# A change to a kernel

A Trainium2 kernel in Tile. Each change is traced through the code before it is run; then its result is given, and at the end why.

## The inputs

From the reference program:

~~~python
D_MODEL = 1024
BATCH = 1
SEQ = 512
DEPTH = 2
GRID_W = 64
CTX_LEN = 256
HEAD_DIM = 64
H_ATT = 6
H_KV = 2
H_RET = 4
H_SSD = 6
SSD_GROUPS = 2
SSD_STATE = 128
SSD_CONV = 5
D_ATT = H_ATT * HEAD_DIM
D_KV = H_KV * HEAD_DIM
D_RET = H_RET * HEAD_DIM
D_SSD = H_SSD * HEAD_DIM
D_XBC = D_SSD + 2 * SSD_GROUPS * SSD_STATE
D_MIX = D_ATT + D_RET + D_SSD
D_FF = 4 * D_MODEL
IN_SPLITS = (D_ATT, D_KV, D_KV, D_RET, D_RET, D_RET, D_RET, D_SSD, D_XBC, 2 * H_SSD)
D_IN = sum(IN_SPLITS)
Q_BLOCK = 128
CHUNK = 128
ROPE_THETA = 10000.0
EPS = 1e-6
F32 = jnp.float32
kernel_name = 'hybrid_parallel_heads_dit_block'
_first_inputs = setup_inputs
_narrow_inputs = setup_inputs
~~~

The reference program's inputs, by name, type and shape:

~~~text
x: float32 [1, 512, 1024]
c: float32 [1, 1024]
ctx: float32 [1, 256, 1024]
c_ctx: float32 [1024]
w_mod: float32 [2, 1024, 6144]
b_mod: float32 [2, 6144]
norm_g: float32 [2, 4, 1024]
w_in: float32 [2, 1024, 2956]
w_out: float32 [2, 1024, 1024]
q_norm_g: float32 [2, 64]
k_norm_g: float32 [2, 64]
ret_decay_logit: float32 [2, 2, 4]
ret_gn_g: float32 [2, 256]
ret_gn_b: float32 [2, 256]
ssd_conv_w: float32 [2, 5, 896]
ssd_conv_b: float32 [2, 896]
ssd_dt_bias: float32 [2, 2, 6]
ssd_a_log: float32 [2, 2, 6]
ssd_d: float32 [2, 6]
ssd_norm_g: float32 [2, 384]
w_ff1: float32 [2, 1024, 4096]
w_ff2: float32 [2, 4096, 1024]
~~~

## The kernel

This version passes the check below. Parts that the changes do not touch are left out, as marked.

~~~python
from contextlib import ExitStack
import numpy as np
import concourse.bass as bass
import concourse.tile as tile
from concourse import mybir
from concourse._compat import with_exitstack
F32 = mybir.dt.float32
F32R = mybir.dt.float32r
F16 = mybir.dt.float16
I32 = mybir.dt.int32
BF16 = mybir.dt.bfloat16
AF = mybir.ActivationFunctionType
ALU = mybir.AluOpType
AX = mybir.AxisListType
PSUM = bass.MemoryType.PSUM
DRAM = bass.MemoryType.DRAM
D = 1024
SEQ = 512
CTX = 256
TOK = SEQ + CTX
DEPTH = 2
KC = D // 128
FF = 4 * D
GRID_W = 64
THETA = 10000.0
EPS = 1e-6
C_ID, C_TU, C_TL, C_COS, C_SIN, C_END = 0, 128, 256, 384, 640, 896
STRIP = 1152
QA, KA, VA, QR, KR, VR, GR, Z0, XBC, DT0 = 0, 384, 512, 640, 896, 1152, 1408, 1664, 2048, 2944
R_B, R_G, R_CW, R_CB, R_SG, R_END = 0, 48, 80, 115, 122, 125
P_QG, P_KG, P_DTB, P_AL, P_RD, P_SD, P_END = 0, 64, 128, 140, 152, 160, 166
# ... lines 32 to 50 left out
def bc(ap, axis, n):
    a = ap.unsqueeze(axis)
    shape = list(a.shape)
    shape[axis] = n
    return a.broadcast_to(shape)
# ... lines 56 to 85 left out
):
    nc = tc.nc
    V, S, G, T = nc.vector, nc.scalar, nc.gpsimd, nc.tensor
    def dump(name, ap):
        if dbg is not None and name in dbg:
            nc.sync.dma_start(dbg[name], ap)
    cp = ctx.enter_context(tc.tile_pool(name="cp", bufs=1))
    sm = ctx.enter_context(tc.tile_pool(name="sm", bufs=2))
    wp = ctx.enter_context(tc.tile_pool(name="wp", bufs=1))
    pp = ctx.enter_context(tc.tile_pool(name="pp", bufs=2, space=PSUM))
    dp = ctx.enter_context(tc.tile_pool(name="dp", bufs=1, space=DRAM))
    def pA(shape, name):
        return pp.tile(shape, F32, tag="pa", name=name)
    def pB(shape, name):
        return pp.tile(shape, F32, tag="pb", name=name)
    def pC(shape, name):
        return pp.tile(shape, F32, tag="pc", name=name)
    cst = cp.tile([128, C_END], F32, name="cst")
    nc.sync.dma_start(cst, cst_d)
    ident = cst[:, C_ID : C_ID + 128]
    triu = cst[:, C_TU : C_TU + 128]
    tril = cst[:, C_TL : C_TL + 128]
    cosv = cst[:, C_COS : C_COS + 256].rearrange("p (t d) -> p t d", t=4)
    sinv = cst[:, C_SIN : C_SIN + 256].rearrange("p (t d) -> p t d", t=4)
    strip = cp.tile([128, STRIP], F16, name="strip")
    nc.sync.dma_start(strip, strip_d)
    ones = cp.tile([128, 1], F32, name="ones")
    G.memset(ones, 1.0)
    zero = cp.tile([1, 2], BF16, name="zero")
    G.memset(zero, 0.0)
    onehot = cp.tile([128, 12], F32R, name="onehot")
    V.tensor_tensor(onehot, cst[:, C_ID : C_ID + 12], cst[:, C_ID + 32 : C_ID + 44], ALU.add)
    def transpose(o, i):
        T.transpose(o, i, ident[: i.shape[0], : i.shape[0]])
    def rsqrt(y, xin, n):
        h = sm.tile([128, n], F32, tag="rq_h", name="rq_h")
        t = sm.tile([128, n], F32, tag="rq_t", name="rq_t")
        i = sm.tile([128, n], I32, tag="rq_i", name="rq_i")
        V.tensor_single_scalar(i, xin.bitcast(I32), 1, ALU.arith_shift_right)
        V.tensor_scalar(y.bitcast(I32), i, -1.0, float(0x5F3759DF), ALU.mult, ALU.add)
        V.tensor_scalar(h, xin, -0.5, None, ALU.mult)
        for _ in range(3):
            if n == 1:
                V.scalar_tensor_tensor(t, y, h, y, ALU.mult, ALU.mult)
            else:
                V.tensor_tensor(t, y, y, ALU.mult)
                V.tensor_tensor(t, t, h, ALU.mult)
            V.scalar_tensor_tensor(y, t, 1.5, y, ALU.add, ALU.mult)
    def softplus(y, xin, n):
        e = sm.tile([128, n], F32, tag="sp_e", name="sp_e", bufs=1)
        s = sm.tile([128, n], F32, tag="sp_s", name="sp_s", bufs=1)
        q = sm.tile([128, n], F32, tag="sp_q", name="sp_q", bufs=1)
        V.scalar_tensor_tensor(e, xin, -1.0, xin, ALU.mult, ALU.min)
        S.activation(e, e, AF.Exp)
        V.tensor_scalar(s, e, 2.0, None, ALU.add)
        V.reciprocal(s, s)
        V.tensor_tensor(s, s, e, ALU.mult)
        V.tensor_tensor(q, s, s, ALU.mult)
        V.tensor_scalar(e, q, 2.0 / 17, 2.0 / 15, ALU.mult, ALU.add)
        for k in (13, 11, 9, 7, 5, 3, 1):
            V.tensor_tensor(e, e, q, ALU.mult)
            V.tensor_scalar(e, e, 2.0 / k, None, ALU.add)
        V.tensor_tensor(e, e, s, ALU.mult)
        V.scalar_tensor_tensor(y, xin, 0.0, e, ALU.max, ALU.add)
    def wraw(src, shape, name):
        r = wp.tile([128, 1024], F32, tag="wr", name=f"wr_{name}", bufs=3)
        v = r[:, : shape[1] * shape[2]].rearrange("p (a b) -> p a b", a=shape[1])
        for s_ap, c0, n0 in src:
            nc.sync.dma_start(v[:, :, c0 : c0 + n0], s_ap)
        return v
    def wunit(src, shape, name, lo_eng=None, pool=None):
        h = (pool or wp).tile([128, 2048], F32R, tag="wh", name=f"wh_{name}", bufs=1 if pool else 3)
        l = (pool or wp).tile([128, 2048], F32R, tag="wl", name=f"wl_{name}", bufs=1 if pool else 3)
        A, n = shape[1], shape[2]
        hv = h[:, : A * n].rearrange("p (a b) -> p a b", a=A)
        lv = l[:, : A * n].rearrange("p (a b) -> p a b", a=A)
        step = A if A * n <= 1024 else A // 2
        for a0 in range(0, A, step):
            r = wraw(src(a0, step), (128, step, n), f"{name}_{a0}")
            S.activation(hv[:, a0 : a0 + step], r, AF.Copy)
            (lo_eng or V).tensor_tensor(lv[:, a0 : a0 + step], r, hv[:, a0 : a0 + step].bitcast(F32), ALU.subtract)
        return hv, lv
    def wcols(w, k0, cols):
        return lambda a0, an: [(krows(w, k0 + a0, an, c, n), o, n) for c, o, n in cols]
    def krows(w, k0, kn, c0, cn):
        return w[k0 * 128 : (k0 + kn) * 128, c0 : c0 + cn].rearrange("(k p) n -> p k n", p=128)
    crow = sm.tile([16, 128], F32, tag="crow", name="crow", bufs=1)
    nc.sync.dma_start(crow[0:8], c[0].rearrange("(k p) -> k p", p=128))
    nc.sync.dma_start(crow[8:16], c_ctx.rearrange("(k p) -> k p", p=128))
    cps = pC([128, 16], "cps")
    transpose(cps, crow)
    craw = sm.tile([128, 16], F32, tag="craw", name="craw")
    cth = sm.tile([128, 16], F32, tag="cth", name="cth")
    S.activation(craw, cps, AF.Copy, scale=0.5)
    S.activation(cth, craw, AF.Tanh)
    csil = cp.tile([128, KC, 2], F32, name="csil")
    V.scalar_tensor_tensor(csil.rearrange("p k v -> p v k"), cth.rearrange("p (v k) -> p v k", v=2), 1.0,
                           craw.rearrange("p (v k) -> p v k", v=2), ALU.add, ALU.mult)
    chl = cp.tile([128, KC, 4], F32R, name="chl")
    V.tensor_copy(chl[:, :, 0:4:2], csil)
    V.tensor_tensor(chl[:, :, 1:4:2], csil, chl[:, :, 0:4:2].bitcast(F32), ALU.subtract)
    grow = [dp.tile([2, 2, D], F32, name=f"grow{l}") for l in range(DEPTH)]
    pcol = [cp.tile([128, R_END], F32, name=f"pcol{l}") for l in range(DEPTH)]
    abc = [cp.tile([128, 4, KC, 2], F32, name=f"abc{l}") for l in range(DEPTH)]
    def load_pcol(l):
        r = sm.tile([R_END, 128], F32, tag="prow", name=f"prow{l}", bufs=1)
        v = lambda ap: ap.rearrange("(k p) -> k p", p=128)
        for r0, n, ap in (
            (R_B, 48, b_mod[l]),
            (R_G, 32, norm_g[l].rearrange("a b -> (a b)")),
            (R_CB, 7, conv_b[l]),
            (R_SG, 3, ssd_norm_g[l]),
        ):
            nc.sync.dma_start(r[r0 : r0 + n], v(ap))
        nc.sync.dma_start(r[R_CW : R_CW + 35], conv_w[l].rearrange("s (k p) -> (s k) p", p=128))
        q = pC([128, R_END], f"pps{l}")
        transpose(q, r)
        S.activation(pcol[l], q, AF.Copy)
        V.tensor_scalar(pcol[l][:, R_CW : R_CB + 7], pcol[l][:, R_CW : R_CB + 7], 0.5, None, ALU.mult)
    def mod_cols(l, sec, q, nrow):
        which = sec // 2
        k0 = 4 * (sec % 2)
        o = pC([128, 4, nrow], f"mps{l}_{sec}")
        for k in range(4):
            transpose(o[:, k, :], q[:, k * 128 : (k + 1) * 128])
        t = sm.tile([128, 2, 4], F32, tag="mc_t", name=f"mc{l}_{sec}")
        tk = t.rearrange("p s k -> p k s")
        boff = R_B + 4 * sec
        bcol = bc(pcol[l][:, boff : boff + 4], 2, 2)
        if nrow == 2:
            V.tensor_tensor(tk, o, bcol, ALU.add)
        else:
            u = sm.tile([128, 4, 4], F32, tag="mc_u", name=f"mu{l}_{sec}")
            S.activation(u, o, AF.Copy)
            V.tensor_tensor(tk, u[:, :, 0:4:2], u[:, :, 1:4:2], ALU.add)
            V.tensor_tensor(tk, tk, bcol, ALU.add)
        g0 = R_G + {0: 0, 1: 0, 2: 8, 3: 0, 4: 16, 5: 24}[which] + k0
        gcol = pcol[l][:, g0 : g0 + 4]
        if which in (0, 3):
            V.tensor_copy(abc[l][:, 1 if which == 0 else 3, k0 : k0 + 4, :], tk)
        elif which in (1, 4):
            V.scalar_tensor_tensor(abc[l][:, 0 if which == 1 else 2, k0 : k0 + 4, :], tk, 1.0, bc(gcol, 2, 2),
                                   ALU.add, ALU.mult)
        else:
            V.tensor_tensor(t, t, bc(gcol, 1, 2), ALU.mult)
            o = pC([8, 128], f"gps{l}_{sec}")
            transpose(o, t.rearrange("p s k -> p (s k)"))
            r = sm.tile([8, 128], F32, tag="grow", name=f"grow{l}_{sec}")
            S.activation(r, o, AF.Copy)
            for st in range(2):
                dst = grow[l][which // 3, st, k0 * 128 : (k0 + 4) * 128]
                nc.sync.dma_start(dst.rearrange("(k p) -> k p", p=128), r[4 * st : 4 * st + 4])
    def mod_exact(l, sec, raw):
        q = pB([2, 512], f"mq{l}_{sec}")
        for k in range(KC):
            v = raw(f"m{l}_{sec}_{k}")
            nc.sync.dma_start(v, w_mod[l, k * 128 : (k + 1) * 128, sec * 512 : (sec + 1) * 512])
            T.matmul(q, csil[:, k, :], v, start=k == 0, stop=k == KC - 1)
            yield
        r = sm.tile([4, 512], F32, tag="mrow", name=f"mr{l}_{sec}", bufs=1)
        S.activation(r[0:2], q, AF.Copy)
        mod_cols(l, sec, r[0:2], 2)
    def mod_split(l, sec, pool=None):
        q = pB([4, 512], f"mq{l}_{sec}")
        for u in range(4):
            if pool is None:
                if u % 2 == 0:
                    hu, lu = wunit(wcols(w_mod[l], 2 * u, [(sec * 512, 0, 512)]), (128, 4, 512), f"m{l}_{sec}_{u}", G)
                h, lo = hu[:, 2 * (u % 2) : 2 * (u % 2) + 2], lu[:, 2 * (u % 2) : 2 * (u % 2) + 2]
            else:
                h = pool.tile([128, 2, 512], F32R, tag="mh", name=f"mh{l}_{sec}_{u}")
                lo = pool.tile([128, 2, 512], F32R, tag="ml", name=f"ml{l}_{sec}_{u}")
                r = wraw(wcols(w_mod[l], 0, [(sec * 512, 0, 512)])(2 * u, 2), (128, 2, 512), f"m{l}_{sec}_{u}")
                S.activation(h, r, AF.Copy)
                V.tensor_tensor(lo, r, h.bitcast(F32), ALU.subtract)
            for k in range(2):
                for w in (h, lo):
                    T.matmul(q, chl[:, 2 * u + k, :], w[:, k, :], start=(u == 0 and k == 0 and w is h),
                             stop=(u == 3 and k == 1 and w is lo))
            if u < 3:
                yield
        r = sm.tile([4, 512], F32, tag="mrow", name=f"mr{l}_{sec}", bufs=1)
        S.activation(r, q, AF.Copy)
        mod_cols(l, sec, r, 4)
        yield
    def gate_row(pool, l, which, stream):
        g = pool.tile([128, D], F32, tag="gate", name=f"gr{l}{which}{stream}")
        nc.sync.dma_start(g, grow[l][which, stream].partition_broadcast(128))
        return g
    def norm_stat(src, junk):
        ss = sm.tile([128, 1], F32, tag="nss", name="nss")
        rs = sm.tile([128, 1], F32, tag="nrs", name="nrs")
        S.activation(junk, src, AF.Square, accum_out=ss)
        V.tensor_scalar(ss, ss, 1.0 / D, EPS, ALU.mult, ALU.add)
        rsqrt(rs, ss, 1)
        return rs
    def modulate(q, xv, tt, l, which, hT, lo_eng=None):
        st = 0 if tt < 4 else 1
        for k in range(KC):
            A = abc[l][:, 2 * which, k, st : st + 1]
            B = abc[l][:, 2 * which + 1, k, st : st + 1]
            if k >= KC // 2:
                S.activation(xv[:, k, :], q[:, k, :], AF.Identity, bias=B, scale=A)
            else:
                V.tensor_scalar(xv[:, k, :], q[:, k, :], A, B, ALU.mult, ALU.add)
        hi, lo = hT
        S.activation(hi[:, tt], xv, AF.Copy)
        (lo_eng or V).tensor_tensor(lo[:, tt], xv, hi[:, tt].bitcast(F32), ALU.subtract)
    def norm_tile(src, xh, tt, l, which, hT, lo_eng=None):
        rs = norm_stat(src, xh)
        S.activation(xh, src, AF.Copy, scale=rs)
        q = pA([128, KC, 128], "nps")
        for k in range(KC):
            transpose(q[:, k, :], xh[:, k * 128 : (k + 1) * 128])
        modulate(q, xh.rearrange("p (k t) -> p k t", k=KC), tt, l, which, hT, lo_eng)
    def mm3(o, a, b, first, last):
        T.matmul(o, a[0], b[0], start=first, stop=False)
        T.matmul(o, a[0], b[1], start=False, stop=False)
        T.matmul(o, a[1], b[0], start=False, stop=last)
    xmid = [dp.tile([TOK, D], F32, name=f"xmid{l}") for l in range(DEPTH)]
    xend = dp.tile([TOK, D], F32, name="xend")
    def rows(ap, tt):
        return ap[tt * 128 : (tt + 1) * 128, :]
    def x_in(l, tt):
        if l == 0:
            return rows(x[0], tt) if tt < 4 else rows(xctx[0], tt - 4)
        return rows(xend, tt)
    def tiles(pool, name, n=6):
        return (pool.tile([128, n, KC, 128], F32R, tag="bigh", name=f"{name}_h"),
                pool.tile([128, n, KC, 128], F32R, tag="bigl", name=f"{name}_l"))
    def big(pool, name, ntok=TOK):
        return (pool.tile([128, KC, ntok], F32R, tag="bigh", name=f"{name}_h"),
                pool.tile([128, KC, ntok], F32R, tag="bigl", name=f"{name}_l"))
    def mixers(l, mp, hT, alloc_mix):
        wc = l < DEPTH - 1
        NQ = 6 if wc else 4
        NT = NQ * 128
        t3 = lambda shape, name, dt=F32: mp.tile(shape, dt, tag="t3", name=f"{name}{l}", bufs=4)
        u3 = lambda shape, name, dt=F32: mp.tile(shape, dt, tag="u3", name=f"{name}{l}", bufs=6)
        n9 = lambda shape, name, dt=F32: mp.tile(shape, dt, tag="n9", name=f"{name}{l}", bufs=2)
        m6 = lambda shape, name, dt=F32: mp.tile(shape, dt, tag="m6", name=f"{name}{l}", bufs=3)
        s1 = lambda shape, name, dt=F32: mp.tile(shape, dt, tag="s1", name=f"{name}{l}", bufs=3)
        par = pars[l]
        qad = dp.tile([TOK, 384], F32, name=f"qad{l}")
        kad = dp.tile([TOK, 128], F32, name=f"kad{l}")
        vad = dp.tile([TOK, 128], F32, name=f"vad{l}")
        qrd = dp.tile([TOK, 256], F32, name=f"qrd{l}")
        krd = dp.tile([TOK, 256], F32, name=f"krd{l}")
        vrd = dp.tile([TOK, 256], F32, name=f"vrd{l}")
        sgd = dp.tile([TOK, 256], F32, name=f"sgd{l}")
        szd = dp.tile([TOK, 384], F32, name=f"szd{l}")
        ssdd = dp.tile([TOK, 384], F32, name=f"ssdd{l}")
        attd = dp.tile([384, TOK], F32, name=f"attd{l}")
        tv = lambda d, n=6: d[0 : n * 128].rearrange("(t p) c -> p t c", p=128)
        v3 = lambda ap: ap.rearrange("p (h d) -> p h d", d=64)
        v4 = lambda ap: ap.rearrange("p (h x d) -> p h x d", x=2, d=32)
        hh, hl = hT
        def tm_group(name, n, cols, nt, consume, banks=(pB,)):
            us = [wunit(wcols(w_in[l], 4 * u, cols), (128, 4, n), f"{name}{l}{u}") for u in range(2)]
            for tt in range(nt):
                q = banks[tt % len(banks)]([128, 512], f"{name}p{l}{tt}")
                for k in range(KC):
                    mm3(q[:, :n], (hh[:, tt, k, :], hl[:, tt, k, :]),
                        (us[k // 4][0][:, k % 4, :], us[k // 4][1][:, k % 4, :]), k == 0, k == KC - 1)
                consume(tt, q)
                yield
        def run(gen, n=99):
            for _ in range(n):
                if next(gen, 0) == 0:
                    break
        def stage(n, name):
            return mp.tile([128, 512], F32, tag="st", name=f"st_{name}{l}", bufs=3)[:, :n]
        def rope(st, t, nh):
            t2 = s1([128, 384], "rp")[:, : nh * 64]
            sv = sinv[:, t].rearrange("p (x d) -> p x d", x=2)
            G.tensor_tensor(v4(t2)[:, :, :, 0:16], v4(st)[:, :, :, 16:32], bc(sv[:, :, 0:16], 1, nh), ALU.mult)
            G.tensor_tensor(v4(t2)[:, :, :, 16:32], v4(st)[:, :, :, 0:16], bc(sv[:, :, 16:32], 1, nh), ALU.mult)
            G.tensor_tensor(v3(st), v3(st), bc(cosv[:, t], 1, nh), ALU.mult)
            G.tensor_tensor(st, st, t2, ALU.add)
        def qk_norm(q, st, t, nh, goff, ms=None):
            n = nh * 64
            late = ms is not None
            if not late:
                ms = sm.tile([128, 8], F32, tag="qk_m", name="qk_m")[:, :nh]
                rs = sm.tile([128, 8], F32, tag="qk_r", name="qk_r")[:, :nh]
            sq = s1([128, 384], "sq")[:, :n]
            S.activation(sq, q, AF.Square)
            S.activation(st, q, AF.Copy)
            V.tensor_reduce(ms, v3(sq), AX.X, ALU.add)
            G.tensor_tensor(v3(st), v3(st), bc(par[:, goff : goff + 64], 1, nh), ALU.mult)
            if t < 4:
                rope(st, t, nh)
            if not late:
                V.tensor_scalar(ms, ms, 1.0 / 64, EPS, ALU.mult, ALU.add)
                rsqrt(rs, ms, nh)
                G.tensor_tensor(v3(st), v3(st), bc(rs, 2, 64), ALU.mult)
        dtr = mp.tile([128, 6, 12], F32, tag="dtr", name=f"dtr{l}")
        def c_kv(t, q):
            st = stage(256, f"kv{t}")
            V.tensor_tensor(dtr[:, t, :], q[:, 256:268], par[:, P_DTB : P_DTB + 12], ALU.add)
            S.activation(st[:, 128:256], q[:, 128:256], AF.Copy)
            qk_norm(q[:, 0:128], st[:, 0:128], t, 2, P_KG)
            nc.sync.dma_start(tv(kad)[:, t, :], st[:, 0:128])
            nc.sync.dma_start(tv(vad)[:, t, :], st[:, 128:256])
        run(tm_group("kv", 268, [(KA, 0, 256), (DT0, 256, 12)], 6, c_kv, (pB, pC)))
        def mod_secs(*secs):
            if l == 0:
                for s in secs:
                    yield from mod_split(0, s)
        def chain(*gens):
            for g in gens:
                yield from g
        mods_gen = mod_secs(*range(4, 10))
        dtv = mp.tile([128, 6, 12], F32, tag="dtv", name=f"dtv{l}")
        la = mp.tile([128, 6, 12], F32, tag="la", name=f"la{l}")
        fcol = mp.tile([128, 6, 64], F32, tag="fcol", name=f"fcol{l}")
        wst = mp.tile([128, 6, 12], F32, tag="wst", name=f"wst{l}")
        dec = mp.tile([128, 6, 12], F32, tag="dec", name=f"dec{l}")
        expf = mp.tile([128, 6, 12], F32, tag="expf", name=f"expf{l}")
        ncol = mp.tile([128, 6, 12], F32, tag="ncol", name=f"ncol{l}")
        frow = u3([128, TOK], "frow", F32R)
        def decays():
            softplus(dtv.rearrange("p a b -> p (a b)"), dtr.rearrange("p a b -> p (a b)"), 72)
            ea = sm.tile([128, 12], F32, tag="ea", name=f"ea{l}")
            S.activation(ea, par[:, P_AL : P_AL + 12], AF.Exp)
            V.scalar_tensor_tensor(la, dtv, -1.0, bc(ea, 1, 6), ALU.mult, ALU.mult)
            lav = la.rearrange("p a b -> p (a b)")
            G.memset(fcol, 0.0)
            q = pC([128, 3, 72], f"cum{l}")
            T.matmul(q[:, 0], triu, lav, start=True, stop=True)
            T.matmul(q[:, 1], tril, lav, start=True, stop=True)
            T.matmul(q[:, 2], ones.broadcast_to([128, 128]), lav, start=True, stop=True)
            qc6 = q.rearrange("p x (a b) -> p x a b", a=6)
            for o in (0, 32):
                S.activation(fcol[:, :, o : o + 6], qc6[:, 0, :, 0:6], AF.Copy)
                S.activation(fcol[:, :, o + 6 : o + 12], qc6[:, 1, :, 6:12], AF.Copy)
            S.activation(dec, qc6[:, 2], AF.Exp)
            S.activation(expf, fcol[:, :, 0:12], AF.Exp)
            V.tensor_tensor(wst, qc6[:, 2], fcol[:, :, 0:12], ALU.subtract)
            S.activation(wst, wst, AF.Exp)
            V.tensor_tensor(wst, wst, dtv, ALU.mult)
            V.tensor_scalar(ncol, fcol[:, :, 0:12], -1.0, None, ALU.mult)
            G.memset(frow[64:128].bitcast(F32), 0.0)
            q = pA([64, TOK], f"frp{l}")
            for t in range(6):
# ... lines 431 to 433 left out
        BT, CT = {}, {}
# ... lines 435 to 438 left out
        def conv_chunk(j):
            on = wc or j < 5
            h, lo = cwu[j]
            cin = t3([128, 776], "cin")
# ... lines 443 to 487 left out
        def ssd_mask(g):
            q = pA([128, 6, 128], f"G{l}{g}")
            for t in range(NQ):
                T.matmul(q[:, t, :], BT[g][:, tcol(t) : tcol(t) + 128], CT[g][:, tcol(t) : tcol(t) + 128], start=True, stop=True)
            gfb[g] = m6([128, 2, 6, 128], f"gfb{g}")
            V.tensor_tensor(gfb[g][:, 0, :NQ], q[:, :NQ], bc(triu, 1, NQ), ALU.mult)
            V.tensor_tensor(gfb[g][:, 1, :NQ], q[:, :NQ], gfb[g][:, 0, :NQ], ALU.subtract)
        mats = {}
        def ssd_head_a(h):
# ... lines 497 to 499 left out
            for d in range(2):
# ... lines 501 to 504 left out
                T.matmul(qv[:, 0:512], oh, frow[:, 0:512], start=True, stop=True)
                if wc:
                    T.matmul(qv[:, 512:768], oh, frow[:, 512:768], start=True, stop=True)
                for t in range(NQ):
# ... lines 509 to 519 left out
        def ssd_head_b(h):
            o = 64 * (h % 2)
            xc = slice((h // 2) * 128, (h // 2 + 1) * 128)
            for t0, t1 in ((0, 4), (4, 6))[: 2 if wc else 1]:
                q = pC([128, t1 - t0, 128], f"yi{l}{h}{t0}")
                for t in range(t0, t1):
                    T.matmul(q[:, t - t0, :], mats[h][:, t, :], xs_tok[:, t, xc], start=True, stop=True)
                yv = y_tok[:, t0:t1, h * 64 : (h + 1) * 64]
                V.tensor_tensor(yv, yv, q[:, :, o : o + 64], ALU.add)
        sst = [mp.tile([128, 6, 64], F32, tag=f"S{d}", name=f"S{l}{d}") for d in range(2)]
        orders = ([4, 5, 0, 1, 2, 3], [5, 4, 3, 2, 1, 0])
        def ssd_state(i):
            for d in range(2):
# ... lines 533 to 536 left out
                if i < 5:
                    vw = s1([128, 6, 64], "vw")
                    G.tensor_tensor(vw, v3(xs_tok[:, t]), bc(wst[:, t, hs], 2, 64), ALU.mult)
                if i > 0 and (wc or t < 4):
                    q = pC([128, 6, 64], f"in{l}{d}{i}")
                    for g in range(2):
# ... lines 543 to 559 left out
        qss = mp.tile([128, 6, 6], F32, tag="qss", name=f"qss{l}")
        qrs = mp.tile([128, 6, 6], F32, tag="qrs", name=f"qrs{l}")
        G.memset(qss, 1.0)
        def c_qa(t, q):
            st = stage(384, f"qa{t}")
            qk_norm(q[:, 0:384], st, t, 6, P_QG, qss[:, t, :])
            nc.sync.dma_start(tv(qad)[:, t, :], st)
        def c_krv(t, q):
            st = stage(512, f"krv{t}")
            S.activation(st, q, AF.Copy)
            if t < 4:
                rope(st[:, 0:256], t, 4)
            nc.sync.dma_start(tv(krd)[:, t, :], st[:, 0:256])
            nc.sync.dma_start(tv(vrd)[:, t, :], st[:, 256:512])
        def c_qg(t, q):
            st = stage(512, f"qg{t}")
            th = s1([128, 384], f"th{t}")[:, 0:256]
            S.activation(st[:, 0:256], q[:, 0:256], AF.Copy)
            S.activation(th, q[:, 256:512], AF.Tanh, scale=0.5)
            S.activation(st[:, 256:512], q[:, 256:512], AF.Copy, scale=0.5)
            V.scalar_tensor_tensor(st[:, 256:512], th, 1.0, st[:, 256:512], ALU.add, ALU.mult)
            nc.sync.dma_start(tv(sgd)[:, t, :], st[:, 256:512])
            if t < 4:
                rope(st[:, 0:256], t, 4)
            nc.sync.dma_start(tv(qrd)[:, t, :], st[:, 0:256])
        def c_z(t, q):
            st = stage(384, f"zt{t}")
            hz = s1([128, 384], f"zh{t}")
            S.activation(st, q[:, 0:384], AF.Tanh, scale=0.5)
            S.activation(hz, q[:, 0:384], AF.Copy, scale=0.5)
            V.scalar_tensor_tensor(st, st, 1.0, hz, ALU.add, ALU.mult)
            nc.sync.dma_start(tv(szd)[:, t, :], st)
# ... lines 592 to 603 left out
        ssq = sm.tile([128, 6], F32, tag="ssq", name=f"ssq{l}")
        rq = sm.tile([128, 6], F32, tag="rqs", name=f"rqs{l}")
# ... lines 606 to 617 left out
        def dup_T(d, h, nt, nm):
            dd = t3([128, 6, 2, 64], f"dd{nm}")
            for j in range(2):
                nc.sync.dma_start(dd[:, :nt, j, :], tv(d, nt)[:, :, h * 64 : (h + 1) * 64])
            q = pA([128, TOK], f"dT{nm}{l}")
            for t in range(nt):
                transpose(q[:, t * 128 : (t + 1) * 128], dd[:, t].rearrange("p a b -> p (a b)"))
            return q[:, : nt * 128]
        def stack_k(d, h, nm):
            q = dup_T(d, h, 6, f"k{nm}")
            k1 = u3([128, TOK], f"k1{nm}", F32R)
            S.activation(k1, q, AF.Copy, scale=0.125)
            V.scalar_tensor_tensor(k1[64:128], q[64:128], 0.125, k1[64:128].bitcast(F32), ALU.mult, ALU.subtract)
            return k1
        def split_q(d, h, nm):
            q = dup_T(d, h, NQ, f"q{nm}")
            qh = u3([128, TOK], f"qh{nm}", F32R)
            ql = u3([128, TOK], f"ql{nm}", F32R)
            S.activation(qh[:, :NT], q, AF.Copy)
            V.tensor_tensor(ql[:, :NT], q, qh[:, :NT].bitcast(F32), ALU.subtract)
            return qh, ql
# ... lines 639 to 648 left out
        def att_prep(h):
            if h % 3 == 0:
                ak[h // 3] = stack_k(kad, h // 3, f"a{h // 3}")
            aq[h] = split_q(qad, h, f"a{h}")
        def att_head(h):
# ... lines 654 to 656 left out
            den = sm.tile([128, 6], F32, tag="den", name=f"den{l}{h}")
            mx = sm.tile([128, 6], F32, tag="mx", name=f"mx{l}{h}")
            odd = h % 2
            main, other = (slice(64, 128), slice(0, 64)) if odd else (slice(0, 64), slice(64, 128))
            for tp in range(NQ // 2):
                k0, nk = (0, 6) if tp < 2 else (4, 2)
                PT = [m6([128, 2, 3, 256], f"PT{h}{tp}{i}", F32R) for i in range(2 if nk == 6 else 1)]
# ... lines 664 to 690 left out
                for kt in range(nk):
                    for j in range(2):
                        T.matmul(o, vat[:, k0 + kt, hk, :], PT[kt // 3][:, j, kt % 3, :], start=kt == 0 and j == 0,
                                 stop=kt == nk - 1 and j == 1)
                f = s1([128, 256], f"fo{h}{tp}")[main]
                S.activation(f, o[other], AF.Copy)
                V.tensor_tensor(f, f, o[main], ALU.add)
                nc.sync.dma_start(attd[h * 64 : (h + 1) * 64, tp * 256 : (tp + 1) * 256], f)
                yield
        lg = sm.tile([128, 8], F32, tag="lg", name=f"lg{l}")
        ng = sm.tile([128, 8], F32, tag="ng", name=f"ng{l}")
        nlg = sm.tile([128, 8], F32, tag="nlg", name=f"nlg{l}")
        lb7 = sm.tile([128, 8], F32, tag="lb7", name=f"lb7{l}")
# ... lines 704 to 708 left out
        def ret_decay_strip(h):
            W = n9([128, 1536], f"W{h}")
# ... lines 711 to 721 left out
        def ret_prep(h):
            rk[h] = stack_k(krd, h, f"r{h}")
            rqq[h] = split_q(qrd, h, f"r{h}")
        def ret_head(h):
            k1 = rk[h]
            qh, ql = rqq[h]
            W = rw[h]
# ... lines 729 to 732 left out
            T.matmul(y.rearrange("p t d -> p (t d)")[:, : NQ * 64], zero[:, 0:1].broadcast_to([1, 128]),
                     zero[:, 0:1].broadcast_to([1, NQ * 64]), start=True, stop=False)
            items = [(kt,) for kt in range(6)] + ([(4, 5)] if wc else [])
            for it in items:
                n = 512 // len(it)
                q = pC([128, 512], f"rs{l}{h}{it[0]}")
                R = stage(512, f"R{h}{it[0]}")
# ... lines 740 to 752 left out
                for j, kt in enumerate(it):
                    for t in range(4) if len(it) == 1 else (4, 5):
                        c0 = t * 128 if len(it) == 1 else j * 256 + (t - 4) * 128
                        T.matmul(y[:, t, :], R[:, c0 : c0 + 128], vrr[:, kt, h * 64 : (h + 1) * 64],
                                 start=False, stop=(it is items[-1] and kt == 5 and t in (NQ - 1, 5)))
                yield
            S.activation(ry[pr][:, :NQ, h % 2, :], y[:, :NQ], AF.Copy)
            if h % 2:
                n2 = 2 * NQ
                y = ry[pr].rearrange("p t h d -> p (t h) d")[:, :n2]
                mu = sm.tile([128, 12], F32, tag="mu", name=f"mu{l}{pr}")[:, :n2]
                var = sm.tile([128, 12], F32, tag="var", name=f"var{l}{pr}")[:, :n2]
                rs = sm.tile([128, 12], F32, tag="grs", name=f"grs{l}{pr}")[:, :n2]
                V.tensor_reduce(mu, y, AX.X, ALU.add)
                V.tensor_scalar(mu, mu, 1.0 / 64, None, ALU.mult)
                V.tensor_tensor(y, y, bc(mu, 2, 64), ALU.subtract)
                sq = t3([128, 12, 64], f"dsq{pr}")
                S.activation(sq[:, :n2], y, AF.Square)
                V.tensor_reduce(var, sq[:, :n2], AX.X, ALU.add)
                V.tensor_scalar(var, var, 1.0 / 64, EPS, ALU.mult, ALU.add)
                rsqrt(rs, var, n2)
                gb = s1([128, 2, 128], f"gb{pr}")
                for i, ap in enumerate((ret_gn_g[l], ret_gn_b[l])):
                    nc.sync.dma_start(gb[:, i], ap[pr * 128 : (pr + 1) * 128].partition_broadcast(128))
                sgt = t3([128, 6, 128], f"sgl{pr}")
                nc.sync.dma_start(sgt[:, :NQ], tv(sgd, NQ)[:, :, pr * 128 : (pr + 1) * 128])
                V.tensor_tensor(y, y, bc(rs, 2, 64), ALU.mult)
                d2 = ry[pr].rearrange("p t h d -> p t (h d)")[:, :NQ]
                G.tensor_tensor(d2, d2, bc(gb[:, 0], 1, NQ), ALU.mult)
                V.tensor_tensor(d2, d2, bc(gb[:, 1], 1, NQ), ALU.add)
                V.tensor_tensor(d2, d2, sgt[:, :NQ], ALU.mult)
                put_tok(3 + pr, d2)
        def put(kc, q, scale=None, lo_eng=None):
            hi = mh[:, kc, :NT]
            S.activation(hi, q, AF.Copy, scale=1.0 if scale is None else scale)
            if scale is None:
                (lo_eng or V).tensor_tensor(ml[:, kc, :NT], q, hi.bitcast(F32), ALU.subtract)
            else:
                V.scalar_tensor_tensor(ml[:, kc, :NT], q, scale, hi.bitcast(F32), ALU.mult, ALU.subtract)
        def put_tok(kc, f):
            q = pA([128, TOK], f"sT{l}{kc}")
            for t in range(NQ):
                transpose(q[:, t * 128 : (t + 1) * 128], f[:, t, :])
            put(kc, q[:, :NT], None if kc < 5 else pcol[l][:, R_SG + kc - 5 : R_SG + kc - 4])
        def put_ssd(j):
            f = t3([128, 6, 128], f"fr{j}")
            nc.sync.dma_start(f[:, :NQ], tv(ssdd, NQ)[:, :, j * 128 : (j + 1) * 128])
            put_tok(5 + j, f)
        def put_att(j):
            f = t3([128, TOK], f"fa{j}")
            nc.sync.dma_start(f[:, :NT], attd[j * 128 : (j + 1) * 128, :NT])
            put(j, f[:, :NT], None, G)
        fill = chain(tm_group("krv", 512, [(KR, 0, 512)], 6, c_krv),
                     tm_group("qg", 512, [(QR, 0, 256), (GR, 256, 256)], NQ, c_qg), mods_gen)
        att_prep(0)
        for h in range(6):
            if h < 5:
                att_prep(h + 1)
            else:
                ret_decay_strip(0)
            for _ in att_head(h):
                run(fill, 1)
        mixT = alloc_mix()
        mh, ml = mixT
        vrr = m6([128, 6, 256], "vrr")
        nc.sync.dma_start(vrr, tv(vrd))
        ret_prep(0)
        puts = [lambda j=j: put_ssd(j) for j in range(3)] + [lambda j=j: put_att(j) for j in range(3)]
        for h in range(4):
            if h < 3:
                ret_decay_strip(h + 1)
                ret_prep(h + 1)
            for i, _ in enumerate(ret_head(h)):
                run(fill, 1)
                if i % 4 == 1 and puts:
                    puts.pop(0)()
        run(fill)
        return mixT
    def wout_phase(l, cpool, mixT, h2T):
        NQ = 6 if l < DEPTH - 1 else 4
        mh, ml = mixT
        order = [5, 6, 7, 0, 1, 2, 3, 4]
        us = [[wunit(wcols(w_out[l], 4 * u, [(half * 512, 0, 512)]), (128, 4, 512), f"o{l}{half}{u}", None,
                     cpool if half == 1 and u == 0 else None) for u in (1, 0)][::-1] for half in range(2)]
        for tt in range(NQ):
            cols = slice(tt * 128, (tt + 1) * 128)
            st = 0 if tt < 4 else 1
            if tt in (0, 4):
                g1 = gate_row(cpool, l, 0, st)
            q = []
            for half in range(2):
                q.append((pB, pC)[tt % 2]([128, 512], f"op{l}{half}{tt}"))
                for i, k in enumerate(order):
                    mm3(q[half], (mh[:, k, cols], ml[:, k, cols]),
                        (us[half][k // 4][0][:, k % 4, :], us[half][k // 4][1][:, k % 4, :]), i == 0, i == KC - 1)
            sandwich(cpool, q, g1, x_in(l, tt), rows(xmid[l], tt), tt, l, 1, h2T, V)
    def sandwich(pool, o, gate, xsrc, xdst, tt, nl, nwhich, hT, eng):
        xt = pool.tile([128, D], F32, tag="xt", name="xt", bufs=2)
        t = pool.tile([128, D], F32, tag="tt", name="tt", bufs=2)
        nc.sync.dma_start(xt, xsrc)
        ss = sm.tile([128, 2], F32, tag="oss", name="oss")
        rs = sm.tile([128, 1], F32, tag="ors", name="ors")
        hv = (slice(0, 512), slice(512, 1024))
        for j in range(2):
            S.activation(t[:, hv[j]], o[j], AF.Square, accum_out=ss[:, j : j + 1])
        V.tensor_tensor(ss[:, 0:1], ss[:, 0:1], ss[:, 1:2], ALU.add)
        V.tensor_scalar(ss[:, 0:1], ss[:, 0:1], 1.0 / D, EPS, ALU.mult, ALU.add)
        rsqrt(rs, ss[:, 0:1], 1)
        for j in range(2):
            V.scalar_tensor_tensor(t[:, hv[j]], o[j], rs, gate[:, hv[j]], ALU.mult, ALU.mult)
        eng.tensor_tensor(xt, xt, t, ALU.add)
        nc.sync.dma_start(xdst, xt)
        if hT is not None:
            norm_tile(xt, t, tt, nl, nwhich, hT, eng)
    def ff_phase(l, fp, h2T, alloc_next):
        wc = l < DEPTH - 1
        NQ = 6 if wc else 4
        NT = NQ * 128
        hh, hl = h2T
        acc = [fp.tile([128, D], F32, tag="acc", name=f"acc{l}{t}", bufs=NQ) for t in range(NQ)]
        NB = FF // 512
        def load_w1(b, v):
            return wunit(wcols(w_ff1[l], 0, [(b * 512 + v * 256, 0, 256)]), (128, 8, 256), f"f{l}{b}{v}")
        w1 = load_w1(0, 0)
        secs = [(0, 10), (0, 11)] + [(1, s) for s in range(12)] if wc else []
        mods_gen = (y for m, s in secs for y in mod_split(m, s, fp))
        for b in range(NB):
            uu = []
            for v in range(2):
                wh, wl = w1 if v == 0 else load_w1(b, 1)
                for fc in range(2):
                    fs = slice(fc * 128, (fc + 1) * 128)
                    q = pA([128, TOK], f"f1{l}{b}{v}{fc}")
                    for t0, t1 in ((0, 512), (512, NT)):
                        if t0 < t1:
                            qv = q[:, t0:t1].rearrange("p (t c) -> p t c", c=128)
                            ts = slice(t0 // 128, t1 // 128)
                            for k in range(KC):
                                mm3(qv, (wh[:, k, fs], wl[:, k, fs]), (hh[:, ts, k, :], hl[:, ts, k, :]),
                                    k == 0, k == KC - 1)
                    r = fp.tile([128, NT], F32, tag="r", name=f"r{l}", bufs=2)
                    uh = fp.tile([128, NT], F32R, tag="uh", name=f"uh{l}", bufs=4)
                    ul = fp.tile([128, NT], F32R, tag="ul", name=f"ul{l}", bufs=4)
                    S.activation(r, q[:, :NT], AF.Relu)
                    G.tensor_tensor(r, r, r, ALU.mult)
                    V.tensor_copy(uh, r)
                    V.tensor_tensor(ul, r, uh.bitcast(F32), ALU.subtract)
                    uu.append((uh, ul))
            w2 = [wunit(wcols(w_ff2[l], b * 4 + v * 2, [(0, 0, 1024)]), (128, 2, 1024), f"g{l}{b}{v}") for v in range(2)]
            if b == NB - 1 and wc:
                hTn = alloc_next()
            qs = {}
            def ff2(tt, fpart):
                cols = slice(tt * 128, (tt + 1) * 128)
                if tt not in qs:
                    qs[tt] = [P([128, 512], f"f2{l}{b}{tt}{half}") for half, P in enumerate((pB, pC))]
                for half in range(2):
                    ns = slice(half * 512, (half + 1) * 512)
                    for f in fpart:
                        mm3(qs[tt][half], (uu[f][0][:, cols], uu[f][1][:, cols]),
                            (w2[f // 2][0][:, f % 2, ns], w2[f // 2][1][:, f % 2, ns]), f == 0, f == 3)
            for tt in range(NQ):
                if tt == 0:
                    ff2(0, (0, 1, 2))
                    ff2(1, (0, 1, 2))
                ff2(tt, (0, 1, 2, 3) if tt > 1 else (3,))
                for half in range(2):
                    ns = slice(half * 512, (half + 1) * 512)
                    if b == 0:
                        V.tensor_copy(acc[tt][:, ns], qs[tt][half])
                    else:
                        V.tensor_tensor(acc[tt][:, ns], acc[tt][:, ns], qs[tt][half], ALU.add)
                if tt == 1 and b < NB - 1:
                    w1 = load_w1(b + 1, 0)
                if wc:
                    next(mods_gen, None)
                    if tt == 5:
                        next(mods_gen, None)
                if b == NB - 1:
                    st = 0 if tt < 4 else 1
                    if tt in (0, 4):
                        g2 = gate_row(fp, l, 1, st)
                    dst = rows(xend, tt) if wc else rows(out[0], tt)
                    sandwich(fp, (acc[tt][:, 0:512], acc[tt][:, 512:1024]), g2, rows(xmid[l], tt), dst, tt, l + 1, 0,
                             hTn if wc else None, G if tt < NQ - 1 else V)
        return hTn if wc else None
    pars = {}
    def load_par(l):
        pars[l] = cp.tile([128, P_END], F32, tag="par", name=f"par{l}")
        for o, n, ap in (
            (P_QG, 64, q_norm_g[l]),
            (P_KG, 64, k_norm_g[l]),
            (P_DTB, 12, dt_bias[l].rearrange("a b -> (a b)")),
            (P_AL, 12, a_log[l].rearrange("a b -> (a b)")),
            (P_RD, 8, ret_decay[l].rearrange("a b -> (a b)")),
            (P_SD, 6, ssd_d[l]),
        ):
            nc.sync.dma_start(pars[l][:, o : o + n], ap.partition_broadcast(128))
    def start(mp, hT):
        raws = [lambda name, tag=tag, n=n: mp.tile([128, 776], F32, tag=tag, name=name, bufs=n)[:, :512]
                for tag, n in (("u3", 6), ("t3", 4))]
        gemv = (y for sec in range(4) for y in mod_exact(0, sec, raws[sec % 2]))
        xT = []
        big9 = [mp.tile([128, 2304], F32, tag="n9", name=f"x9{i}", bufs=2) for i in range(2)]
        big6 = [mp.tile([128, 1536], F32, tag="m6", name=f"x6{i}", bufs=3) for i in range(2)]
        xT = [b[:, o : o + D] for b, o in ((big9[0], 0), (big9[0], D), (big9[1], 0), (big9[1], D), (big6[0], 0), (big6[1], 0))]
        for tt in range(6):
            t = wp.tile([128, D], F32, tag="wr", name=f"x0{tt}", bufs=3)
            nc.sync.dma_start(t, x_in(0, tt))
            for _ in range(5):
                next(gemv, None)
            rs = norm_stat(t, xT[tt])
            V.tensor_scalar(t, t, rs, None, ALU.mult)
            q = pA([128, KC, 128], f"xps{tt}")
            for k in range(KC):
                transpose(q[:, k, :], t[:, k * 128 : (k + 1) * 128])
            qf = q.rearrange("p k t -> p (k t)")
            S.activation(xT[tt][:, 0:512], qf[:, 0:512], AF.Copy)
            V.tensor_copy(xT[tt][:, 512:1024], qf[:, 512:1024])
            if tt == 0:
                load_pcol(0)
                load_par(0)
        for _ in gemv:
            pass
        for tt in range(6):
            xv = xT[tt].rearrange("p (k t) -> p k t", k=KC)
            modulate(xv, xv, tt, 0, 0, hT)
    L = ExitStack()
    pa = L.enter_context(tc.tile_pool(name="pa", bufs=1))
    hT = tiles(pa, "h0")
    with tc.tile_pool(name="m0", bufs=1, side="right") as mp:
        start(mp, hT)
        mixT = mixers(0, mp, hT, lambda: big(pa, "mix0"))
    dump("mix0", mixT[0].bitcast(F32))
    R = ExitStack()
    pr = R.enter_context(tc.tile_pool(name="pr", bufs=1, side="right"))
    h2T = tiles(pr, "h20")
    with tc.tile_pool(name="c0", bufs=1) as cpool:
        wout_phase(0, cpool, mixT, h2T)
    L.close()
    dump("h20", h2T[0].bitcast(F32))
    load_pcol(1)
    load_par(1)
    with tc.tile_pool(name="f0", bufs=1) as fp:
        hT = ff_phase(0, fp, h2T, lambda: tiles(pr, "h1"))
    dump("h1", hT[0].bitcast(F32))
    with tc.tile_pool(name="m1", bufs=1) as mp:
        mixT = mixers(1, mp, hT, lambda: big(pr, "mix1", SEQ))
    dump("mix1", mixT[0].bitcast(F32))
    L = ExitStack()
    pa = L.enter_context(tc.tile_pool(name="pa1", bufs=1))
    h2T = tiles(pa, "h21", 4)
    with tc.tile_pool(name="c1", bufs=1) as cpool:
        wout_phase(1, cpool, mixT, h2T)
    R.close()
    with tc.tile_pool(name="f1", bufs=1, side="right") as fp:
        ff_phase(1, fp, h2T, None)
    L.close()
_INS = ["x", "c", "ctx", "c_ctx", "w_mod", "b_mod", "norm_g", "w_in", "w_out", "q_norm_g", "k_norm_g",
        "ret_decay_logit", "ret_gn_g", "ret_gn_b", "ssd_conv_w", "ssd_conv_b", "ssd_dt_bias", "ssd_a_log",
        "ssd_d", "ssd_norm_g", "w_ff1", "w_ff2"]
def kernel(**inputs):
    import concourse.bacc as bacc
    from concourse.bass_utils import run_bass_kernel_spmd
    nc = bacc.Bacc("TRN2", target_bir_lowering=False, num_devices=1)
    arrays = {f"in_{n}_dram": np.ascontiguousarray(np.asarray(inputs[n])) for n in _INS}
    cst, strip = shape_constants()
    arrays["cst_dram"] = cst
    arrays["strip_dram"] = strip
    aps = [nc.dram_tensor(n, a.shape, mybir.dt.from_np(a.dtype), kind="ExternalInput").ap() for n, a in arrays.items()]
    o = nc.dram_tensor("out_0_dram", (1, SEQ, D), F32, kind="ExternalOutput").ap()
    with tile.TileContext(nc) as tc:
        tile_hybrid_backbone(tc, *aps, o)
    r = run_bass_kernel_spmd(nc, [arrays], core_ids=[0])
    return r.results[0]["out_0_dram"]
~~~

## The check

Each version is built for the chip and then run in the instruction-level simulator with its race detector on. The run must end, and the outputs must be finite and agree with the reference within bounds. A version can fail by a data race, a semaphore race, a deadlock, NaN or inf, wrong values, a read of memory that it has not written, or a refusal by the build. The simulator fills memory that was never written with NaN and refuses most reads of bytes that still belong to an earlier tile. Tile gives a tile its slot at its first write; tiles of one tag take their slots in the order in which the code first writes them, while other ready work may be reordered; a deadlock over slots is found when the kernel is built.

## Change 1, to the kernel above

~~~diff
--- before.py
+++ after.py
@@ -262,12 +262,11 @@
                 for w in (h, lo):
                     T.matmul(q, chl[:, 2 * u + k, :], w[:, k, :], start=(u == 0 and k == 0 and w is h),
                              stop=(u == 3 and k == 1 and w is lo))
-            if u < 3:
-                yield
-        r = sm.tile([4, 512], F32, tag="mrow", name=f"mr{l}_{sec}", bufs=1)
-        S.activation(r, q, AF.Copy)
+            if u == 3:
+                r = sm.tile([4, 512], F32, tag="mrow", name=f"mr{l}_{sec}", bufs=1)
+                S.activation(r, q, AF.Copy)
+            yield
         mod_cols(l, sec, r, 4)
-        yield
     def gate_row(pool, l, which, stream):
         g = pool.tile([128, D], F32, tag="gate", name=f"gr{l}{which}{stream}")
         nc.sync.dma_start(g, grow[l][which, stream].partition_broadcast(128))
@@ -925,9 +924,11 @@
                 if tt == 1 and b < NB - 1:
                     w1 = load_w1(b + 1, 0)
                 if wc:
-                    next(mods_gen, None)
-                    if tt == 5:
+                    for _ in range(3 if b == NB - 1 and tt > 2 else 1):
                         next(mods_gen, None)
+                if wc and b == NB - 1 and tt == NQ - 1:
+                    for _ in mods_gen:
+                        pass
                 if b == NB - 1:
                     st = 0 if tt < 4 else 1
                     if tt in (0, 4):
~~~

### Trace

1. The diff, hunk by hunk.
 - Hunk 1, `mod_split`: the `mrow` tile (`sm`, bufs=1, [4,512] F32) and the copy `S.activation(r, q, AF.Copy)` move inside the `u` loop under `if u == 3`. Every `u` now yields. `mod_cols(l, sec, r, 4)` moves past the fourth yield, and the closing yield goes. Touched: tags `mrow`, `pb` (q), `pc` (in `mod_cols`), `mc_t`, `mc_u`, `grow`.
 - Hunk 2, `ff_phase`: one `next(mods_gen, None)` per `tt`, or three when `b == NB - 1 and tt > 2`. The extra call at `tt == 5` goes. A drain loop over `mods_gen` is added at the last `tt` of the last `b`, ahead of `sandwich`.

2. Yield counts. Before, a section yielded after u=0, 1, 2 and again after `mod_cols`, which is 4. Now it yields after u=0, 1, 2, 3, also 4. The difference is that the `mod_cols` of section s runs at the start of the resume that also issues u=0 of section s+1. For the last section it runs only when the generator is resumed a fifth time and ends.

3. Does the last section's `mod_cols` still run in `ff_phase`? `secs` holds 2 + 12 = 14 sections, so 56 yields. NB = 4096/512 = 8. Before: 8 × 7 = 56 calls. Now: b=0..6 gives 7 × 6 = 42. At b=7, tt=0, 1, 2 add 3 (45), and tt=3, 4, 5 add 9 (54). Yields 55 and 56 remain, plus the tail with `mod_cols(1, 11, r, 4)`. `for _ in mods_gen: pass` takes the two yields and resumes once more until exhaustion, so the tail runs. For layer 1, `secs` is `[]`, and both new pieces sit behind `wc`.

4. Does the last section run in `mixers(0)`? `mod_secs(4..9)` is 24 yields, chained behind `tm_group` krv (6) and qg (6), 36 in all. `run(fill)` uses n=99 and stops only when `next(gen, 0) == 0`. A bare yield returns None, and None == 0 is false, so it continues to exhaustion and `mod_cols(0, 9)` is issued before `return mixT`. Lines 592 to 603 are left out and may advance `mods_gen` early, but the final `run(fill)` still drains whatever remains of that generator.

5. Which name does `mod_cols` receive? In the pool branch `r` is first the `wraw` view. It is read by `S.activation(h, r, ...)` and the subtract, then at u=3 it is rebound to the `mrow` tile after the matmuls. No later iteration rebinds it. In the branch without a pool, `r` is bound only at u=3. Either way `mod_cols` gets [4,512], fully written by the copy of all four rows of `q`, and `nrow=4` slices `q[:, k*128:(k+1)*128]`. Every byte read was written.

6. Can another tile take the `mrow` slot while it lives across the yield? The writers are `mod_exact` and `mod_split`. `start` drains `gemv` before `mixers`, and sections run one after another within one generator. The next `mrow` first write is four resumes later, after the transposes that read this one, and Tile's release depends on those accessors.

7. Are consumers of modulation columns still behind their writers in code?
 - `gate_row(fp, 0, 1, st)` at b=7 reads `grow[0][1]`, made by (0,10) and (0,11). Their `mod_cols` run in calls 5 and 9, at b=0 and b=1.
 - `norm_tile(..., l + 1, 0, ...)` at b=7, tt=0 reads `abc[1][:, 0]` and `abc[1][:, 1]`, made by (1,0)..(1,3), which are sections 2 to 5 counted from 0. The `mod_cols` of section 5 runs in call 25, the first of b=4. That is before b=7.
 - `wout_phase(0)` reads `grow[0][0]` and `abc[0][:, 2:4]` from sections 4 to 9, complete at the end of `mixers(0)`.
 - Layer 1's later users read sections (1,4)..(1,11), complete after the drain.
 The DRAM rows in `grow` are Tile tiles, so store and load are tracked.

8. PSUM slots of `pb` (bufs=2). Question: can an open `q` of `mod_split` plus two open `qs` tiles lock up? At each block start `ff2(0, (0, 1, 2))` and `ff2(1, (0, 1, 2))` both want a `pb` slot. With 6 calls per block the count at boundaries is 6, 12, 18, 24, 30, 36, 42, and modulo 4 that is 2, 0, 2, 0, 2, 0, 2. At 0 the `q` is already copied to `mrow` by u=3, so its slot frees. At 2 the `q` holds one slot, `qs[0]` the other, and `qs[1]` must wait. `ff2(tt, (0, 1, 2, 3) if tt > 1 else (3,))` for tt=0 writes an existing tile with no need of `qs[1]`, so it can go first as ready work. The `acc` add then reads `qs[0]`, and its slot passes to `qs[1]`. The `q`'s own u=2 and u=3 need no further `pb` tile. No cycle closes.

9. PSUM slots of `pc` (bufs=2). The deferred `mod_cols` takes `o`, then for gates a second tile. At tt=0 `qs[1]` holds one `pc` slot. `qs[0]` is evacuated earlier in code, so `o` gets its slot. `o` is read by `S.activation(u, o, AF.Copy)` and freed for the gate transpose. `qs[1]` closes at tt=1 without a new tile. At other `tt` both `qs` halves are already read before the `next` calls.

10. The triple calls at tt=3..5 and the drain. `mh` and `ml` have one buffer each, so consecutive units serialise: each unit's matmuls read `h` and `lo` before the next write. `wr` has 3 slots, each freed by its Copy and subtract. No `load_w1` is pending at b=7, since that line needs `b < NB - 1`. `hTn` takes the `bigh` slot after ff1 of b=7, and nothing in the drain waits on it. The drain precedes the last `sandwich` and the close of `f0`, so its pool tiles are alive.

11. Accumulation in `q`. Start is only at u=0, k=0, `w is h`, and stop at u=3. The Trainium skill (PSUM page) says `first_mm` clears the whole bank's bits on the written quadrants. `mod_cols` of the prior section now precedes the next section's start, but it writes a `pc` bank, and `q` owns its own `pb` bank across yields. Sums are intact.

12. Left-out parts of `att_head` and `ret_head` decide how their PSUM tiles sit beside `q`. `q` is open over the same four calls as before, and only `mod_cols` moves one call later, so no verdict is drawn from those lines.

13. Weighing: no fault followed from any step. The riskiest new access is `mod_cols` reading `mrow` after the yield, particularly for the final section (1,11). `for _ in mods_gen` closes it in `ff_phase`, and `run(fill)` closes it in `mixers`. The forecast is that the version builds, runs and agrees with the reference.

Verdict before the run: it passes the check (chance of passing: 91 in 100).

### Result

The version passed the check.

## Why change 1 passed

A near version produced NaN or inf:

~~~text
NonfiniteError: grow1_94 has 65536 nan elements, 50%
~~~

From that version to this one:

~~~diff
--- before.py
+++ after.py
@@ -925,7 +925,9 @@
                     w1 = load_w1(b + 1, 0)
                 if wc:
-                    next(mods_gen, None)
-                    if tt == 5:
+                    for _ in range(3 if b == NB - 1 and tt > 2 else 1):
                         next(mods_gen, None)
+                if wc and b == NB - 1 and tt == NQ - 1:
+                    for _ in mods_gen:
+                        pass
                 if b == NB - 1:
                     st = 0 if tt < 4 else 1
~~~

The weak point is the end of the last section. With the yield moved ahead of `mod_cols(l, sec, r, 4)`, that call for (1, 11) runs only if the generator is resumed after its final yield. In `ff_phase`, 14 sections give 56 yields. The changed version makes 42 calls over b=0..6, then 3 + 9 = 12 at b=7, leaving two yields and the tail. `for _ in mods_gen: pass` takes them, so the store into `grow[1][1, st, 512:1024]` is issued. In `mixers(0)`, the `run(fill, 1)` calls, 18 + 28 = 46 against 36 yields, already issue the tail for section 9 ahead of the final `run(fill)`.

The near version kept the old calls: seven a block, 8 × 7 = 56, the last stopping at yield 56. Section 11 has `which` 5 and `k0` 4, so its missing `mod_cols` left columns 512 to 1024 of both streams' gate rows unwritten. Layer 1's `gate_row(fp, l, 1, st)` broadcasts 1024 columns to 128 partitions: 131072 elements, half of them 65536, as in "65536 nan elements, 50%". The message names `grow1_94`; that it is this broadcast read is likely, and the numbers match. In the original kernel `mod_cols` ran before the fourth yield, so 56 calls sufficed. The rule is in the code: statements after a generator's last yield need one more resume.

On a chip. No chip run of this version is shown, and a pass in the simulator leaves that open.

The trace in hindsight. The forecast was right. Step 3 decided it: it recounted 56 yields against 54 calls and named the exhausting loop that issues the tail for (1, 11). Step 4 allowed for left-out lines 592 to 603 and step 12 set aside `att_head` and `ret_head`; neither verdict depends on them. Step 8 relied on `ff2(0, (3,))` going ahead of `ff2(1, ...)` as ready work; the build and run settle that no slot deadlock arises there in this version, as they do for the `pc` slots of step 9.

To carry over. When work in a generator moves past its last yield, count yields against the calls of every caller and check that one further resume, or a loop to exhaustion, issues the tail before its results are read.
